# A change to a kernel

A Trainium2 kernel in raw Bass. Each change is traced through the code before it is run; then its result is given, and at the end why.

## The inputs

From the reference program:

~~~python
D_MODEL = 1024
BATCH = 1
SEQ = 256
DEPTH = 2
HEAD_DIM = 64
N_HEADS = D_MODEL // HEAD_DIM
D_MIX = N_HEADS * HEAD_DIM
H_A = N_HEADS // 2
H_B = N_HEADS - H_A
H_C = N_HEADS // 2
H_D = N_HEADS - H_C
D_FF = 256 * ((8 * D_MODEL + 3 * 256 - 1) // (3 * 256))
FFN_RES_WEIGHT = 0.5
Q_BLOCK = 128
MOBA_BLOCK = 256
MOBA_TOPK = 3
MOBA_Q_BLOCK = 64
DILATED_BRANCHES = ((128, 1), (512, 4), (2048, 16))
ROPE_THETA = 10000.0
RMS_EPS = 1e-6
N_EVEN = (DEPTH + 1) // 2
N_ODD = DEPTH // 2
DEPTH_2 = 1
NORM_EPS = 1e-6
PLE_DIM = 256
RW_HEADS = 8
RW_HEAD_DIM = 64
RW_WIDTH = RW_HEADS * RW_HEAD_DIM
RW_DECAY_LORA = 64
RW_ICLR_LORA = 64
RW_GATE_LORA = 128
RW_GN_EPS = 64e-5
RW_COLS = 3 * RW_WIDTH + 2 * RW_DECAY_LORA + 2 * RW_ICLR_LORA + RW_GATE_LORA
MLA_HEADS = 8
MLA_NOPE_DIM = 64
MLA_ROPE_DIM = 32
MLA_V_DIM = 64
MLA_QK_DIM = MLA_NOPE_DIM + MLA_ROPE_DIM
MLA_Q_RANK = 256
MLA_KV_RANK = 128
MLA_COLS = MLA_Q_RANK + MLA_KV_RANK + MLA_ROPE_DIM
N_BRANCHES = 2
def setup_inputs(seed=0):
    out = dict(first_inputs(seed))
    for name, value in second_inputs(seed + 1).items():
        if name != "x":
            out[name + "_2"] = value
    return out
def setup_inputs(seed=0):
    import zlib
    import numpy as np
    out = dict(_drawn_inputs(seed))
    spreads = {}
    factors = {'norm_ffn1': 2.891,
     'g_q_b': 7.936,
     'g_k_b': 8.0,
     'b_f': 3.716,
     'g_q_c': 6.557,
     'g_k_c': 6.888,
     'g_q_d': 8.0,
     'g_k_d': 8.0,
     'norm_ffn2': 3.442,
     'rw_w2_2': 64.0,
     'rw_a0_2': 3.967,
     'rw_k_k_2': 28.072,
     'rw_k_a_2': 8.646,
     'rw_gn_w_2': 26.584,
     'rw_gn_b_2': 64.0,
     'mla_g_qa_2': 8.0,
     'mla_g_kva_2': 5.497,
     'g_ple_2': 63.96,
     'rw_r_k_2': 5.367,
     'g_ffn_2': 8.0,
     'peer_u_2': 2.873}
    for name, (base, spread) in spreads.items():
        noise = np.random.default_rng([zlib.crc32(name.encode()), seed]).standard_normal(out[name].shape)
        drawn = base * np.exp(spread * noise) if base else spread * noise
        out[name] = __import__('jax').numpy.asarray(drawn.astype(out[name].dtype))
    for name, factor in factors.items():
        out[name] = (out[name] * factor).astype(out[name].dtype)
    return out
~~~

## The kernel

This version passes the check below. Parts that the changes do not touch are left out, as marked.

~~~python
from contextlib import ExitStack
import concourse.bass as bass
import numpy as np
from concourse import mybir
F32 = mybir.dt.float32
U32 = mybir.dt.uint32
F32R = mybir.dt.float32r
I32 = mybir.dt.int32
ACT = mybir.ActivationFunctionType
ALU = mybir.AluOpType
AX = mybir.AxisListType
P = 128
T = 256
# ... lines 14 to 99 left out
    for name, at in VEC.items():
# ... lines 101 to 108 left out
def build(nc, A, out):
    ctx = ExitStack()
    with ctx:
        sb = lambda name, shape, dt=F32: ctx.enter_context(nc.sbuf_tensor(name + "_sb", shape, dt))
        sem = lambda name: ctx.enter_context(nc.semaphore(name))
# ... lines 114 to 118 left out
        RING = 6
# ... lines 120 to 130 left out
        bank = [ctx.enter_context(nc.psum_tensor(f"bank{b}", [P, 512], F32)) for b in range(8)]
        def view(at, *shape, dt=None):
            n = int(np.prod(shape))
            assert at + n <= ARENA
            v = arena[:, at : at + n]
            if dt is not None:
                v = v.bitcast(dt)
            names = "abcde"[: len(shape)]
            if len(shape) == 1:
                return v
            return v.rearrange(f"p ({' '.join(names)}) -> p {' '.join(names)}", **{n_: s for n_, s in zip(names[1:], shape[1:])})
# ... lines 142 to 145 left out
        loaded_x, loaded_c, loaded_v = sem("loaded_x"), sem("loaded_c"), sem("loaded_v")
        slot_loaded = [sem(f"slot{i}_loaded") for i in range(RING)]
        slot_free = sem("slot_free")
        sq_ready, xn_ready = sem("sq_ready"), sem("xn_ready")
        x_ready, y_ready = sem("x_ready"), sem("y_ready")
        gu_ready, silu_ready, h_ready = sem("gu_ready"), sem("silu_ready"), sem("h_ready")
        scaled = sem("scaled")
        full = [sem(f"bank{b}_full") for b in range(8)]
        free = [sem(f"bank{b}_free") for b in range(8)]
        dve_done, act_done, pool_done = sem("dve_done"), sem("act_done"), sem("pool_done")
        named = {}
        def S(name):
            if name not in named:
                named[name] = sem(name)
            return named[name]
        SCALE = {0: 0.125, 1: 0.125, 2: 96.0 ** -0.5}
        fast = lambda name, shape, at_: nc.alloc_sbuf_tensor_at(name + "_sb", shape, F32R, offset=at_)
        hi_ready, split_ready, pair_used = sem("hi_ready"), sem("split_ready"), sem("pair_used")
        xh_ready, hraw_ready, hh_ready = sem("xh_ready"), sem("hraw_ready"), sem("hh_ready")
# ... lines 165 to 194 left out
        def place(kind, g):
            if (kind, g) in (("down", 0), ("up", 1)):
                return 3 if kind == "down" else 4
            if kind == "down":
                return 3 * g + 4 if g < GROUPS - 1 else FFN_SLOTS - 1
            return (max(3 * g - 1, 0)) + (kind == "up")
        fill_of, fills = {}, [0] * 8
        def plan(label, b):
            fills[b] += 1
            assert label not in fill_of, label
            fill_of[label] = (b, fills[b])
        def fill_begin(pe, label):
            b, n = fill_of[label]
            if n > 1:
                pe.wait_ge(free[b], n - 1)
            return bank[b]
        def fill_end(ins, label):
            ins.then_inc(full[fill_of[label][0]], 1)
        def take(eng, label):
            b, n = fill_of[label]
            eng.wait_ge(full[b], n)
            return bank[b]
        def give(ins, label):
            ins.then_inc(free[fill_of[label][0]], 1)
        def filled(eng, label):
            b, n = fill_of[label]
            eng.wait_ge(full[b], n)
        def emptied(eng, label):
            b, n = fill_of[label]
            eng.wait_ge(free[b], n)
# ... lines 225 to 227 left out
            def link(self, eng, ins):
                ins.then_inc(self.s, 1)
                self.n += 1
                eng.wait_ge(self.s, self.n)
        at = {}
# ... lines 233 to 237 left out
            at["ffn", 2 * l + 1] = k; k += 3 * GROUPS
        at["rope"] = k; k += 1
# ... lines 240 to 247 stand in the diff
        at["pg"] = k; k += 4
        split_at = [(at[phase], {"ffn": FFN_SLOTS, "qkv": QKV_SLOTS, "in2": IN2_SLOTS - IN2_FIRST if phase[1] else IN2_FIRST}[phase[0]])
# ... lines 250 to 256 left out
        slot = lambda k, *shape: ring[:, k % RING, 0 : int(np.prod(shape))].rearrange("p (k n) -> p k n", k=shape[0])
        ffn_w = [
            (A["ffn1_w_gate"][0], A["ffn1_w_up"][0], A["ffn1_w_down"][0]),
            (A["ffn2_w_gate"][0], A["ffn2_w_up"][0], A["ffn2_w_down"][0]),
            (A["ffn1_w_gate"][1], A["ffn1_w_up"][1], A["ffn1_w_down"][1]),
            (A["ffn2_w_gate"][1], A["ffn2_w_up"][1], A["ffn2_w_down"][1]),
# ... lines 263 to 265 left out
        rows = lambda w: w.rearrange("(k p) n -> p k n", p=P)
# ... lines 267 to 275 left out
        MIXT = [view(12064 + 256 * j, 256) for j in range(2)]
# ... lines 277 to 294 left out
        PAIRS = {0: (4, 5, 6, 7), 1: (4, 5, 6, 7, 0, 1, 2, 3), 2: (0, 1, 2, 3)}
# ... lines 296 to 335 left out
        def plan_soft(l, n):
            for t in range(n + 4):
# ... lines 338 to 344 left out
                if t >= 4:
                    plan(("mt", l, t - 4), 7)
        US = view(0, 15, T)
        GATES = view(3840, 16, T)
        YM = view(7936, 4, T)
        YR = view(8960, 4, T)
# ... lines 351 to 354 left out
        KR = view(14624, T)
        CQN = view(14880, 2, T)
        CKVN = view(15392, T)
        QM = view(3840, 8, T)
# ... lines 359 to 363 left out
        MIXM = [view(18720 + 256 * j, 256) for j in range(2)]
# ... lines 365 to 397 left out
        LORA = [view(8960, 512), view(9472, 512), view(8448, 512)]
        MG = view(9984, 8, T)
# ... lines 400 to 405 stand in the diff
        ACC = [view(6144, D), view(2048, D)]
        SCR = view(7168, 2, P)
# ... lines 408 to 474 left out
        for pair in range(2):
            for d in range(2):
                plan(("lw", d, pair), 2 * d + pair)
        for pair in range(2):
            for d in range(2):
                plan(("la", d, pair), 4 * (1 - d) + pair)
        for pair in range(2):
            plan(("lg", pair), 2 + pair)
# ... lines 483 to 494 left out
        for w in range(4):
# ... lines 496 to 500 left out
            for l in range(7):
                for u in range(4):
                    plan(("W", w, l, u), u)
# ... lines 504 to 509 stand in the diff
                    for u in range(4 if w < 2 else 0):
                        plan(("bkt", 4 * WAVES[w][0] + u), 4 + u)
# ... lines 512 to 517 left out
                    plan(("ST", w, u), 4 + u)
        for j in range(2):
            plan(("gmean", j), j)
# ... lines 521 to 527 stand in the diff
        for m in range(4):
            plan(("y", 2, m), m)
        plan_norm(7)
# ... lines 531 to 554 left out
        def _(sp):
            def fetch(k, dst, src, i=0, wait=True):
                if wait and k >= RING:
                    who, n = freed(k - RING)
                    sp.wait_ge(who, n + RING * i)
                sp.dma_start(dst, src).then_inc(slot_loaded[k % RING], 16)
            def ffn(f):
                gate, up, down = ffn_w[f]
                def part(kind, g, i=0):
                    k = at["ffn", f] + place(kind, g)
                    n0 = i * 512 + g * 256
                    if kind == "down":
                        fetch(k, slot(k, 2, D), down[bass.ds(n0, 256), :].rearrange("(k p) n -> p k n", p=P), i)
                    else:
                        fetch(k, slot(k, KC, 256), rows(gate if kind == "gate" else up)[:, :, bass.ds(n0, 256)], i)
# ... lines 570 to 583 left out
            def square(k0, w, n):
                for s in range(n):
                    fetch(k0 + s, slot(k0 + s, KC, 256), rows(w)[:, :, s * 256 : (s + 1) * 256])
            sp.wait_ge(loaded_x, 16)
            for l, w_in in ((0, A["w_in_ab"][0]), (1, A["w_in_cd"][0])):
                ffn(2 * l)
                for s in range(QKV_SLOTS):
                    n0 = 2 * D + 256 * s if s < 4 else QK_STEPS[s - 4] * P
                    fetch(at["qkv", l] + s, slot(at["qkv", l] + s, KC, 256), rows(w_in)[:, :, n0 : n0 + 256])
                square(at["wo", l], A["w_out"][l], 4)
                ffn(2 * l + 1)
            w2 = A["w_in_2"][0]
            fetch(at["rope"], slot(at["rope"], KC, 32), rows(w2)[:, :, 2304:2336])
            def in2(i):
                k, n0 = in2_slot(i), 256 * IN2_ORDER[i]
                fetch(k, slot(k, KC, 256), rows(w2)[:, :, n0 : n0 + 256])
            for i in range(IN2_FIRST):
                in2(i)
            k = at["mla"]
            fetch(k, slot(k, 2, 768), rows(A["mla_w_qup_2"][0]))
# ... lines 604 to 616 stand in the diff
            fetch(k, slot(k, 2, 1024), rows(A["w_ple_proj_2"][0]))
            square(at["pg"], A["w_ple_gate_2"][0], 4)
            for tb in range(2):
                for m in range(4):
                    sp.wait_ge(S("tail_xn"), KC * tail_step(9, tb) + 2 * m + 2)
                    sp.dma_start(rows(out)[:, 2 * m : 2 * m + 2, tokens_of(tb)], xn[:, 2 * m : 2 * m + 2, tokens_of(tb)])\
# ... lines 623 to 625 left out
        def _(pe):
            owed = [0]
            owed_pairs = [0]
            def mm(dst, lhsT, rhs, start, stop_, loose=False):
                return pe.matmul(dst, lhsT, rhs, start=start, stop=stop_, skip_group_check=loose)
# ... lines 631 to 634 left out
            def release(ins):
                assert not (owed[0] and owed_pairs[0])
                for n, who in ((owed, slot_free), (owed_pairs, pair_used)):
                    if n[0]:
                        ins.then_inc(who, n[0])
                        n[0] = 0
            def have(k, i=0):
                pe.wait_ge(slot_loaded[k % RING], 16 * (k // RING + 1) + 16 * i)
            def norm(n):
                dst = fill_begin(pe, ("ssq", n))
                for k in range(KC):
# ... lines 646 to 648 left out
                    if k == 0:
                        release(ins)
                fill_end(ins, ("ssq", n))
            def ffn(f, n):
                base, base_s = CHUNKS * f, SPLIT0["ffn", f]
                def gate_up(c, i):
                    b, s, g = bank[4 + c % 2], c % 2, c // 2
                    if c >= 2:
                        pe.wait_ge(scaled, base + c - 1 + 4 * i)
                    for j, kind in enumerate(("gate", "up")):
# ... lines 659 to 663 left out
                        for kk in range(KC):
# ... lines 665 to 668 left out
                            if c == 0 and j + kk == 0:
                                release(first)
# ... lines 671 to 709 left out
            def out_product(l, n_wait, src, order=range(KC)):
# ... lines 711 to 732 left out
            def soft_scores(l, i):
                pair = PAIRS[l][i]
# ... lines 735 to 781 left out
            def soft_mixed(l, i):
                b = fill_begin(pe, ("mt", l, i))
                emptied(pe, ("ov", l, i))
                src = (MIXM if l == 2 else MIXT)[i % 2]
# ... lines 786 to 840 left out
            def layer(l):
# ... lines 842 to 883 left out
                if l == 1:
                    b = fill_begin(pe, ("forget", 1))
                    pe.wait_ge(S("wf_loaded"), 16)
                    for kk in range(KC):
                        ins = mm(b[0:8, 0:T], WF[:, kk, :], xh[:, kk, :].bitcast(F32), kk == 0, False)
                        if kk == 0:
                            release(ins)
# ... lines 891 to 895 left out
                if l == 0:
# ... lines 897 to 899 left out
                    out_product(l, lambda kk: emptied(pe, ("o", 0, kk) if kk < 4 else ("mt", 0, kk - 4)), MIX)
                else:
                    soft(1, 8)
                    out_product(l, lambda kk: emptied(pe, ("mt", 1, (kk + 4) % 8)), MIX, PAIRS[1])
            def second_in():
                def rope_key():
                    have(at["rope"])
                    w = slot(at["rope"], KC, 32)
                    b = fill_begin(pe, ("u", 18))
                    for kk in range(KC):
                        pe.wait_ge(xn_ready, KC * 6 + kk + 1)
                        ins = mm(b[64:96, 0:T], w[:, kk, :], xn[:, kk, :], kk == 0, kk == KC - 1)
                        if kk == 0:
                            release(ins)
                    fill_end(ins, ("u", 18))
                    owed[0] += 1
                def chunks(i):
                    pe.wait_ge(split_ready, SPLIT0["in2", 0] + i + 1)
                    w = [part.rearrange("p (k n) -> p k n", k=KC) for part in (in2_hi(i), in2_lo(i))]
                    for half in range(2):
# ... lines 920 to 922 left out
                        for kk in range(KC):
# ... lines 924 to 927 left out
                            if kk == 0:
                                release(first)
# ... lines 930 to 941 left out
                lora()
                chunks(8)
# ... lines 944 to 950 stand in the diff
                for kk in range(KC):
                    ins = mm(b[:, 0:T], slot(k, KC, 256)[:, kk, (m % 2) * P : (m % 2 + 1) * P], xn[:, kk, :], kk == 0, kk == KC - 1)
                    if kk == 0:
                        release(ins)
                fill_end(ins, ("gate", m))
                owed[0] += m % 2
            def gates(first, last):
                for m in range(first, last):
                    gate(m)
            def latent_squares():
                pe.wait_ge(S("csq_ready"), 2)
                b = fill_begin(pe, ("mssq", 0))
                release(mm(b[:, 0:T], C("ones", P), TMPM[:, 0, :], True, False))
# ... lines 964 to 966 left out
            def queries_keys():
                kq = at["mla"]
                wq, wkv = slot(kq, 2, 768), slot(kq + 1, 1, 1024)
                have(kq)
                pe.wait_ge(S("cn_ready"), 3)
                for h in range(8):
                    b = fill_begin(pe, ("mq", h))
                    for kk in range(2):
                        ins = mm(b[0:96, 0:T], wq[:, kk, h * 96 : h * 96 + 96], CQN[:, kk, :], kk == 0, kk == 1)
                        if h + kk == 0:
                            release(ins)
                    fill_end(ins, ("mq", h))
                owed[0] += 1
                have(kq + 1)
# ... lines 981 to 983 left out
            def turns():
                for j in range(5):
                    b = fill_begin(pe, ("mrot", j))
                    if j < 4:
                        emptied(pe, ("mq", 2 * j))
                        emptied(pe, ("mq", 2 * j + 1))
                        src = QM[64:96, 2 * j : 2 * j + 2, :].rearrange("p a b -> p (a b)")
                    else:
                        emptied(pe, ("u", 18))
                        src = KR[64:96, :]
                    for n0 in range(0, 512 if j < 4 else T, T):
                        ins = mm(b[64:96, n0 : n0 + T], C("turn_mla", 32)[64:96, :], src[:, n0 : n0 + T], True, True)
                        if j + n0 == 0:
                            release(ins)
                    fill_end(ins, ("mrot", j))
            def lora():
# ... lines 1000 to 1002 left out
                for j, name in enumerate(("lw", "la")):
                    for pair in range(2):
                        b = [fill_begin(pe, (name, d, pair)) for d in range(2)]
                        for half in range(2):
                            cols = slice((2 * pair + half) * P, (2 * pair + half + 1) * P)
                            for d in range(2):
                                ps = slice(64 * d, 64 * d + 64)
                                ins = mm(b[d][:, half * T : (half + 1) * T], LORA[j][ps, cols], US[ps, 12 + j, :], True, True)
                                if j + pair + half + d == 0:
                                    release(ins)
                                if half:
                                    fill_end(ins, (name, d, pair))
                for pair in range(2):
                    b = fill_begin(pe, ("lg", pair))
                    for half in range(2):
                        hp = 2 * pair + half
                        ins = mm(b[:, half * T : (half + 1) * T], LORA[2][:, hp * P : (hp + 1) * P], US[:, 14, :], True, True)
                    fill_end(ins, ("lg", pair))
            def key_squares():
                for j in range(2):
                    b = fill_begin(pe, ("kkss", j))
                    pe.wait_ge(S("kksq_ready"), 1)
                    for i in range(2):
                        ins = mm(b[:, i * T : (i + 1) * T], C("heads", P), KQ[:, 2 * j + i, :], True, True)
                        if j + i == 0:
                            release(ins)
                    fill_end(ins, ("kkss", j))
            def values():
                wkv = slot(at["mla"] + 1, 1, 1024)
# ... lines 1032 to 1035 left out
                owed[0] += 1
            def latent():
                pe.wait_ge(S("mrope_ready"), 2)
# ... lines 1039 to 1044 stand in the diff
                    pe.wait_ge(S("shifted"), 3)
                    b = fill_begin(pe, ("vtm", j))
                    for i in range(2):
                        ins = pe.transpose(b[:, i * P : (i + 1) * P], US[:, 8 + 2 * half + i, c * P : (c + 1) * P], ident)
                        if j + i == 0:
                            release(ins)
                    fill_end(ins, ("vtm", j))
                gates(0, 6)
                pe.wait_ge(S("bonus_in_ready"), 1)
                for j in range(2):
# ... lines 1055 to 1060 stand in the diff
                    for u in range(4):
                        j = 4 * d + u
                        for e in range(2):
                            ps = slice(64 * e, 64 * e + 64)
                            b = fill_begin(pe, ("gram", w, u, e))
                            ar = AR[ps, j, c, :, :].rearrange("p a b -> p (a b)")
# ... lines 1067 to 1070 left out
                    for l in range(7):
# ... lines 1072 to 1110 left out
                        for u in range(4):
                            b = fill_begin(pe, ("TT", w, l, u))
                            emptied(pe, ("W", w, l, u))
                            for e in range(2):
# ... lines 1115 to 1117 left out
                                for ps in HALF:
                                    mm(b[ps, HALF[e]], TNTT[u][ps, 1, e, :], WW[u][ps, e, :], True, True)
# ... lines 1120 to 1125 stand in the diff
                        emptied(pe, ("TT", w, 6, u))
                        for e in range(2):
# ... lines 1128 to 1152 left out
                for name in ("gmean", "gvar"):
                    if name == "gvar":
                        gate(15)
                    for j in range(2):
# ... lines 1157 to 1161 left out
                            pe.wait_ge(S("ysq_ready"), 1)
                        src = YR if name == "gmean" else sq
# ... lines 1164 to 1186 stand in the diff
                    b = fill_begin(pe, ("sc", h))
                    emptied(pe, ("pq", 2 * h))
# ... lines 1189 to 1194 left out
                def query(m):
                    h, c = m // 2, m % 2
                    k = at["wq"] + h
                    if c == 0:
                        have(k)
                    b = fill_begin(pe, ("pq", m))
                    for kk in range(KC):
                        if m == 0:
                            pe.wait_ge(xn_ready, KC * 7 + kk + 1)
                        ins = mm(b[:, 0:T], slot(k, KC, 256)[:, kk, c * P : (c + 1) * P], xn[:, kk, :], kk == 0, kk == KC - 1)
                        if kk == 0:
                            release(ins)
                    fill_end(ins, ("pq", m))
                    if c == 1:
                        owed[0] += 1
                        scores(h)
                def tokens():
                    for j in range(4):
                        b = fill_begin(pe, ("htok", j))
                        for i in range(4):
                            ins = pe.transpose(b[:, i * P : (i + 1) * P], xn[:, 4 * (j % 2) + i, (j // 2) * P : (j // 2 + 1) * P], ident)
                            if j + i == 0:
                                release(ins)
                        fill_end(ins, ("htok", j))
                def projection(first):
                    k = at["pp"]
                    if first == 0:
                        have(k)
                        pe.wait_ge(S("p_loaded"), 16)
                    for m in range(first, first + 4):
                        b = fill_begin(pe, ("pp", m))
                        for kk in range(2):
                            ins = mm(b[:, 0:T], slot(k, 2, 1024)[:, kk, m * P : (m + 1) * P], PIN[:, kk, :], kk == 0, kk == 1)
                            if m + kk == first:
                                release(ins)
                        fill_end(ins, ("pp", m))
                    owed[0] += first == 4
# ... lines 1232 to 1310 left out
        def _(act):
            chain = Chain(act_done)
            act.dma_start(xT[:, :, :], rows(A["xT"])).then_inc(loaded_x, 16)
            act.dma_start(con[:, 0:NFIRST], A["con"][:, 0:NFIRST]).then_inc(loaded_c, 16)
            act.dma_start(vec[:, :], A["vec"]).then_inc(loaded_v, 16)
# ... lines 1316 to 1318 left out
            def high(f, kind, g, i=0):
# ... lines 1320 to 1324 left out
                act.activation(whi(f, kind, g), ring[:, k % RING, :], ACT.Copy).then_inc(hi_ready, 1)
            def high_qkv(l, s):
# ... lines 1327 to 1330 left out
                act.activation(qhi(s), ring[:, k % RING, :], ACT.Copy).then_inc(hi_ready, 1)
            def high_in2(s):
# ... lines 1333 to 1336 left out
                act.activation(in2_hi(s), ring[:, k % RING, :], ACT.Copy).then_inc(hi_ready, 1)
            def norm(n):
# ... lines 1339 to 1344 left out
                if n <= 5:
                    name, c0 = norm_g[n]
                    for m in range(4):
                        residual_done(act, n, [m])
                        for k in (2 * m, 2 * m + 1):
                            act.activation(xh[:, k, :], xT[:, k, :], ACT.Copy, scale=V(name, c0 + k)).then_inc(xh_ready, 1)
# ... lines 1351 to 1358 left out
            def root(n):
                if n == 6:
                    high_in2(0)
                src = take(act, ("ssq", n))
# ... lines 1363 to 1365 left out
            def ffn(f, n):
# ... lines 1367 to 1373 left out
                def chunk(c, i=0):
# ... lines 1375 to 1378 left out
                    act.activation(HH[:, c % 2, :], h, ACT.Copy).then_inc(hh_ready, 1)
                    for kind, g in splits_after(c):
                        high(f, kind, g, i)
                    if c == 2 and f == 0:
                        act.dma_start(con[:, NFIRST:NCON], A["con"][:, NFIRST:NCON]).then_inc(S("masks_loaded"), 16)
                        act.dma_start(WF, rows(A["w_in_cd"][0])[:, :, 3 * D : 3 * D + 8]).then_inc(S("wf_loaded"), 16)
                        act.dma_start(small[0:8, 40:41], A["b_f"].rearrange("a n -> n a")).then_inc(S("bf_loaded"), 16)
# ... lines 1386 to 1398 left out
            def soft_exp(l, i):
                for e in range(2):
                    j = (2 * i + e) % 6
                    if l == 2:
                        act.wait_ge(S("max_ready"), 2 * i + e + 1)
                        src, dst = take(act, ("s", l, i, e)), PR2[j]
# ... lines 1405 to 1428 left out
            def stick_keep(p):
                zl = [ZL[2 * (p % 2) + e] for e in range(2)]
                for e in range(2):
                    act.wait_ge(S("z_ready"), 2 * p + e + 1)
                    act.activation(zl[e], bank[fill_of["z", 0, p, e][0]][:, 0:384], ACT.Abs).then_inc(S("abs_ready"), 1)
# ... lines 1434 to 1489 left out
            def second_in():
                for k in range(KC):
                    act.wait_ge(xn_ready, KC * 6 + k + 1)
                    act.activation(x2h[:, k, :], xn[:, k, :], ACT.Copy).then_inc(S("x2h_ready"), 1)
                high_in2(1)
                act.dma_start(LORA[0], A["rw_w2_2"][0].rearrange("d l n -> (d l) n")).then_inc(S("lora_loaded"), 16)
                act.dma_start(LORA[1], A["rw_a2_2"][0].rearrange("d l n -> (d l) n")).then_inc(S("lora_loaded"), 16)
                act.dma_start(LORA[2], A["rw_g2_2"][0]).then_inc(S("lora_loaded"), 16)
# ... lines 1498 to 1530 left out
                for h in range(8):
                    b = take(act, ("mq", h))
                    give(act.activation(QM[0:96, h, :], b[0:96, 0:T], ACT.Copy), ("mq", h))
                for h in range(8):
                    b = take(act, ("mk", h))
                    give(act.activation(KM[0:64, h, :], b[0:64, 0:T], ACT.Copy), ("mk", h))
# ... lines 1537 to 1546 left out
                for name, to in (("lw", None), ("la", RATE)):
                    for pair in range(2):
                        for d in range(2):
                            b = take(act, (name, d, pair))
                            for half in range(2):
                                j, cols = 4 * d + 2 * pair + half, b[:, half * T : (half + 1) * T]
# ... lines 1553 to 1557 left out
                            give(ins, (name, d, pair))
                for pair in range(2):
                    b = take(act, ("lg", pair))
                    give(act.activation(G2[pair][:, :, :], b[:, 0:512].rearrange("p (a t) -> p a t", a=2), ACT.Copy), ("lg", pair))
                chunks(8)
                act.preload_act_table_set("natural_log_exp_and_others")
                for j in range(2):
                    b = take(act, ("mv", j))
                    give(act.activation(VM[:, j, :, 0:HD], b[:, 0:512].rearrange("p (a c) -> p a c", a=8), ACT.Copy), ("mv", j))
            def gates(ms):
                for m in ms:
                    b = take(act, ("gate", m))
                    give(act.activation(GATES[:, m, :], b[:, 0:T], ACT.Copy), ("gate", m))
            def latent():
# ... lines 1572 to 1577 left out
                def factors(d):
                    if d == 0:
                        act.wait_ge(S("rest_ready"), 1)
                        for e in range(2):
                            for pair in range(2):
                                emptied(act, ("la", e, pair))
                    for j in range(4 * d, 4 * d + 4):
# ... lines 1585 to 1590 stand in the diff
                act.wait_ge(S("decay_ready"), 1)
                for d, (q, q_in, s) in enumerate(((CF, CE, -DECAY), (CE, CF, DECAY))):
# ... lines 1593 to 1598 left out
                for hp in range(4):
                    act.activation(sq[:, hp, :], US[:, hp, :], ACT.Copy, scale=V("rw_r_k_2", hp)).then_inc(S("rk_ready"), 1)
                act.wait_ge(S("rate_ready"), 2)
                for j in range(4):
                    b = take(act, ("vtm", j))
                    give(act.activation(VTM[:, j // 2, (j % 2) * T : (j % 2 + 1) * T], b[:, 0:T], ACT.Copy), ("vtm", j))
                gates(range(0, 6))
                for w, (d, c) in enumerate(WAVES):
                    for u in range(4):
                        emptied(act, ("gram", w, u, 0))
                        emptied(act, ("gram", w, u, 1))
                        for ps in HALF:
                            act.activation(NC[u][ps, :, :], M4[u][ps, :, 0, ps], ACT.Copy).then_inc(S("blocks_ready"), 1)
                    gates(WAVE_GATES[w])
                    for u in range(4):
                        b = take(act, ("X", w, u))
                        give(act.activation(XX[u], b[:, 0:P], ACT.Copy), ("X", w, u))
                    if w == 0:
                        act.wait_ge(S("bonus_in_ready"), 1)
                    for j in range(4 * d, 4 * d + 4 if w < 2 else 0):
                        b = take(act, ("bkt", j))
                        give(act.activation(BKTM[:, j, :, :], b[:, 0:T].rearrange("p (k n) -> p k n", k=2), ACT.Copy), ("bkt", j))
                    for l in range(1, 7):
                        ps = HALF[1 - d] if l == 6 else slice(0, P)
# ... lines 1623 to 1628 stand in the diff
                act.preload_act_table_set("natural_log_exp_and_others")
                for j in range(2):
                    emptied(act, ("gmean", j))
                act.activation(sq[:, 0:4, :], YR, ACT.Square).then_inc(S("ysq_ready"), 1)
# ... lines 1633 to 1640 left out
                gates([15])
                act.preload_act_table(ACT.Sigmoid)
# ... lines 1643 to 1651 stand in the diff
                def query_out(m):
                    b = take(act, ("pq", m))
                    give(act.activation(QP[:, m % 4, :], b[:, 0:T], ACT.Copy), ("pq", m))
# ... lines 1655 to 1659 left out
                    act.activation(SC[0][:, 2 * h : 2 * h + 2, :], sc[:, 0, :, :], ACT.Copy)
                    give(act.activation(SC[1][:, 2 * h : 2 * h + 2, :], sc[:, 1, :, :], ACT.Copy), ("sc", h))
                def sums_out(tb):
                    act.wait_ge(S("v_used"), 128 * (tb + 1))
                    for half in range(2):
                        act.activation(ACC[tb][:, 512 * half : 512 * half + 512], bank[2 * tb + half][:, :],
                                       ACT.Copy).then_inc(S("sums_out"), 1)
# ... lines 1667 to 1684 left out
                for m in range(2 * FIRST_HEADS):
                    query_out(m)
                    if m == 1:
                        for j in range(4):
                            b = take(act, ("htok", j))
                            give(act.activation(HTOK[:, j // 2, (j % 2) * 512 : (j % 2 + 1) * 512], b[:, 0:512], ACT.Copy), ("htok", j))
                for u, (tb, h) in enumerate(UNITS):
# ... lines 1692 to 1700 left out
                    for e in range(0, 16, 2 if u == 15 else 1):
# ... lines 1702 to 1719 left out
                        act.activation(DG[q % ND], ident, ACT.Copy, scale=WT[:, tb, 16 * h + e : 16 * h + e + 1]).then_inc(S("diag_ready"), 1)
# ... lines 1721 to 1747 left out
        def _(dve):
# ... lines 1749 to 1856 left out
                give(dve.tensor_copy(dst[:, PAIRS[l][i], :], b[:, 0:T]), ("mt", l, i))
# ... lines 1858 to 2062 left out
            def recurrence():
# ... lines 2064 to 2090 left out
                for w, (d, c) in enumerate(WAVES):
# ... lines 2092 to 2121 left out
                    for u in range(4):
                        b = take(dve, ("O", w, u))
                        y = YR[:, u, c * P : (c + 1) * P]
# ... lines 2125 to 2137 left out
                for j in range(2):
                    b = take(dve, ("gmean", j))
                    ys = flat(YR[:, 2 * j : 2 * j + 2, :])
# ... lines 2141 to 2145 left out
                link(dve.tensor_tensor(YR, YR, sq[:, 4:8, :], ALU.mult))
                for hp in range(4):
                    ins = dve.tensor_scalar(YR[:, hp, :], YR[:, hp, :], V("rw_gn_w_2", hp), V("rw_gn_b_2", hp), ALU.mult, ALU.add)
                link(ins)
                link(dve.tensor_tensor(YR, YR, US[:, 0:4, :], ALU.add))
                for pair in range(2):
                    emptied(dve, ("lg", pair))
                dve.tensor_tensor(YR[:, 0:2, :], YR[:, 0:2, :], G2[0][:, :, :], ALU.mult).then_inc(S("y_rw_ready"), 1)
# ... lines 2154 to 2167 stand in the diff
                for r in range(2):
                    src = scratch if r else scores
                    lo = slice(8 * r, 8 * r + 8)
                    for j in range(n):
                        ins = dve.max(vals[j][:, lo], src[j])
                    link(ins)
                    for j in range(n):
                        ins = dve.max_index(idx[j][:, lo], vals[j][:, lo], src[j])
                        if r == 0:
                            ins = dve.match_replace(scratch[j], vals[j][:, lo], src[j], -3.0e38)
# ... lines 2178 to 2182 left out
            def best_sums(tb, heads):
# ... lines 2184 to 2192 left out
                for half, (op, m) in enumerate(((ALU.logical_shift_right, 4), (ALU.bitwise_and, 15))):
# ... lines 2194 to 2212 left out
            def experts():
# ... lines 2214 to 2232 left out
                def normed(n, tb):
                    name, c0 = norm_g[n]
                    dve.wait_ge(S("tail_rstd"), tail_step(n, tb) + 1)
                    for k in range(KC):
                        dve.scalar_tensor_tensor(out=xn[:, k, tokens_of(tb)], in0=xT[:, k, tokens_of(tb)], scalar=V(name, c0 + k),
                                                 in1=rstd[:, tokens_of(tb)], op0=ALU.mult, op1=ALU.mult).then_inc(S("tail_xn"), 1)
# ... lines 2239 to 2250 left out
                for u, (tb, h) in enumerate(UNITS):
                    for e in range(16):
# ... lines 2253 to 2262 left out
                        if u == 12 and e == 2:
                            normed(8, 0)
                        if u == 15 and e == 2:
                            side(0)
                        if u + 2 < 16:
                            if e == 5:
                                emptied(dve, ("sc", UNITS[u + 2][1]))
                                best_keys(UNITS[u + 2][0], [UNITS[u + 2][1]])
                            if e == 9:
# ... lines 2272 to 2277 stand in the diff
                    if e == 1:
                        dve.wait_ge(S("u_used"), 256)
# ... lines 2280 to 2288 left out
                dve.wait_ge(S("v_summed"), 8)
                dve.wait_ge(S("v_used"), 248)
# ... lines 2291 to 2297 stand in the diff
                normed(9, 1)
            for l in range(2):
# ... lines 2300 to 2310 left out
        def _(pool):
# ... lines 2312 to 2337 left out
            pool.dma_start(POS[64:96, :], A["positions"].partition_broadcast(32)).then_inc(S("pos_loaded"), 16)
# ... lines 2339 to 2342 left out
            for w, (d, c) in enumerate(WAVES):
# ... lines 2344 to 2388 left out
    take = lambda name: np.ascontiguousarray(np.asarray(inputs[name]))
# ... lines 2390 to 2410 left out
~~~

## The check

Each version is built for the chip and then run in the instruction-level simulator with its race detector on. The run must end, and the outputs must be finite and agree with the reference within bounds. A version can fail by a data race, a semaphore race, a deadlock, NaN or inf, wrong values, a read of memory that it has not written, or a refusal by the build. The simulator fills memory that was never written with NaN and refuses most reads of bytes that still belong to an earlier tile.

## Change 1, to the kernel above

~~~diff
--- before.py
+++ after.py
@@ -240,8 +240,13 @@
         at["in2", 0] = k; k += IN2_FIRST
         at["mla"] = k; k += 2
         at["in2", 1] = k; k += IN2_SLOTS - IN2_FIRST
-        at["gates"] = k; k += 8
-        at["br"] = k; k += 4
+        for s in range(5):
+            at["gates", s] = k; k += 1
+        at["br", 0] = k; k += 1
+        for s in range(5, 8):
+            at["gates", s] = k; k += 1
+        for s in range(1, 4):
+            at["br", s] = k; k += 1
         at["wo", 2] = k; k += 4
         at["wq"] = k; k += 8
         at["pp"] = k; k += 1
@@ -400,6 +405,8 @@
         MT = view(12032, 8, T)
         WAVES = [(0, 0), (1, 1), (0, 1), (1, 0)]
         WAVE_GATES = [(6, 7, 8), (9, 10), (11, 12), (13, 14)]
+        WAVE_BRANCH = [(0, 1), (2, 3), (4,), (5,)]
+        MTW = view(2048, 6, T)
         HTOK = view(0, 2, D)
         SC = [view(2048, 16, P), view(4096, 16, P)]
         QP = view(6144, 4, T)
@@ -504,6 +511,8 @@
                 if l:
                     for u in range(4):
                         plan(("TT", w, l, u), 4 + u)
+                    for m in WAVE_BRANCH[w][l - 5 : l - 4] if l >= 5 else ():
+                        plan(("br", 1, m), 3)
                 else:
                     for u in range(4):
                         plan(("X", w, u), u)
@@ -521,7 +530,7 @@
         plan(("gate", 15), 4)
         for j in range(2):
             plan(("gvar", j), 2 + j)
-        for m in range(8):
+        for m in (6, 7):
             plan(("br", 1, m), 4 + m % 4)
         for m in range(8):
             plan(("br", 0, m), m % 4)
@@ -604,13 +613,19 @@
             fetch(k + 1, slot(k + 1, 1, 1024), rows(A["mla_w_kvup_2"][0]))
             for i in range(IN2_FIRST, IN2_SLOTS):
                 in2(i)
-            for s in range(8):
-                k = at["gates"] + s
+            def gate_weights(s):
+                k = at["gates", s]
                 fetch(k, slot(k, KC, 256), rows(w2)[:, :, 2336 + 256 * s : 2592 + 256 * s])
-            k = at["br"]
-            for j, w in enumerate((A["w_br_mla_2"][0], A["w_br_rwkv_2"][0])):
-                for s in range(2):
-                    fetch(k + 2 * j + s, slot(k + 2 * j + s, 4, 512), rows(w)[:, :, s * 512 : (s + 1) * 512])
+            def branch_weights(s):
+                k, w = at["br", s], (A["w_br_mla_2"][0], A["w_br_rwkv_2"][0])[s // 2]
+                fetch(k, slot(k, 4, 512), rows(w)[:, :, s % 2 * 512 : (s % 2 + 1) * 512])
+            for s in range(5):
+                gate_weights(s)
+            branch_weights(0)
+            for s in range(5, 8):
+                gate_weights(s)
+            for s in range(1, 4):
+                branch_weights(s)
             square(at["wo", 2], A["w_out_2"][0], 4)
             square(at["wq"], A["peer_w_q_2"][0], 8)
             k = at["pp"]
@@ -944,7 +959,7 @@
                 key_squares()
                 values()
             def gate(m):
-                k = at["gates"] + m // 2
+                k = at["gates", m // 2]
                 if m % 2 == 0:
                     have(k)
                 b = fill_begin(pe, ("gate", m))
@@ -1039,6 +1054,19 @@
                 for h in (4, 5, 6, 7):
                     emptied(pe, ("mk", h))
                 soft(2, 4)
+            def branch_part(branch, m):
+                src = YM if branch else YR
+                k = at["br", 2 * (1 - branch) + m // 4]
+                b = fill_begin(pe, ("br", branch, m))
+                if m % 4 == 0:
+                    have(k)
+                for kk in range(4):
+                    ins = mm(b[:, 0:T], slot(k, 4, 512)[:, kk, (m % 4) * P : (m % 4 + 1) * P], src[:, kk, :], kk == 0, kk == 3)
+                    if kk == 0:
+                        release(ins)
+                fill_end(ins, ("br", branch, m))
+                if m % 4 == 3:
+                    owed[0] += 1
             def recurrence():
                 for j in range(4):
                     c, half = j // 2, j % 2
@@ -1055,6 +1083,8 @@
                     b = fill_begin(pe, ("bonus", j))
                     fill_end(mm(b[:, 0:512], C("heads", P), US[:, 4 + 2 * j : 6 + 2 * j, :].rearrange("p a b -> p (a b)"), True, True),
                              ("bonus", j))
+                for pair in range(4):
+                    emptied(pe, ("mt", 2, pair))
                 for w, (d, c) in enumerate(WAVES):
                     if w < 2:
                         pe.wait_ge(S("ops_ready"), d + 1)
@@ -1120,6 +1150,8 @@
                                 for ps in HALF:
                                     ins = mm(b[ps, P + e * HD : P + (e + 1) * HD], WW[u][ps, e, :], TNTT[u][ps, 1, e, :], True, True)
                             fill_end(ins, ("TT", w, l, u))
+                        for m in WAVE_BRANCH[w][l - 5 : l - 4] if l >= 5 else ():
+                            branch_part(1, m)
                     for u in range(4):
                         b = fill_begin(pe, ("U", w, u))
                         emptied(pe, ("X", w, u))
@@ -1164,23 +1196,11 @@
                         fill_end(mm(b[:, 0:512], C("heads", P), src[:, 2 * j : 2 * j + 2, :].rearrange("p a b -> p (a b)"), True, True),
                                  (name, j))
             def branches_out():
-                for pair in range(4):
-                    emptied(pe, ("mt", 2, pair))
-                for branch, src in ((1, YM), (0, YR)):
-                    if branch == 0:
-                        pe.wait_ge(S("y_rw_ready"), 2)
-                    for m in range(8):
-                        k = at["br"] + 2 * (1 - branch) + m // 4
-                        b = fill_begin(pe, ("br", branch, m))
-                        if m % 4 == 0:
-                            have(k)
-                        for kk in range(4):
-                            ins = mm(b[:, 0:T], slot(k, 4, 512)[:, kk, (m % 4) * P : (m % 4 + 1) * P], src[:, kk, :], kk == 0, kk == 3)
-                            if kk == 0:
-                                release(ins)
-                        fill_end(ins, ("br", branch, m))
-                        if m % 4 == 3:
-                            owed[0] += 1
+                for m in (6, 7):
+                    branch_part(1, m)
+                pe.wait_ge(S("y_rw_ready"), 2)
+                for m in range(8):
+                    branch_part(0, m)
                 out_product(2, lambda kk: pe.wait_ge(S("merged"), kk + 1), MG)
             def experts():
                 def scores(h):
@@ -1585,6 +1605,9 @@
                         act.activation(KD[:, j, :], RATE[:, j, :], ACT.Identity, bias=REST[:, j % 4 : j % 4 + 1],
                                        scale=V("rw_k_a_2", j % 4)).then_inc(S("factor_ready"), 1)
                 soft(2, 4, {1: key_roots, 4: lambda: factors(0), 5: lambda: factors(1)})
+            def branch_out(m):
+                b = take(act, ("br", 1, m))
+                give(act.activation(MTW[:, m, :] if m < 6 else MT[:, m, :], b[:, 0:T], ACT.Copy), ("br", 1, m))
             def recurrence():
                 for u in range(4):
                     emptied(act, ("mt", 2, u))
@@ -1623,6 +1646,8 @@
                         for u in range(4):
                             b = take(act, ("W", w, l, u))
                             give(act.activation(WW[u][ps, :, :].rearrange("p a b -> p (a b)"), b[ps, 0:P], ACT.Copy), ("W", w, l, u))
+                        for m in WAVE_BRANCH[w][l - 5 : l - 4] if l >= 5 else ():
+                            branch_out(m)
                     for u in range(4):
                         b = take(act, ("U", w, u))
                         give(act.activation(UU[u], b[:, 0:P], ACT.Copy), ("U", w, u))
@@ -1643,9 +1668,8 @@
                 for m in (14, 15):
                     emptied(act, ("gate", m))
                 act.activation(GATES, GATES, ACT.Sigmoid).then_inc(S("gates_ready"), 1)
-                for m in range(8):
-                    b = take(act, ("br", 1, m))
-                    give(act.activation(MT[:, m, :], b[:, 0:T], ACT.Copy), ("br", 1, m))
+                for m in (6, 7):
+                    branch_out(m)
                 act.dma_start(PIN, rows(A["pT"])).then_inc(S("p_loaded"), 16)
                 act.dma_start(KEYS, A["sub_keys_t"].rearrange("h d k -> d h k")).then_inc(S("keys_loaded"), 16)
             def experts():
@@ -2154,14 +2178,16 @@
                 dve.tensor_tensor(YR[:, 2:4, :], YR[:, 2:4, :], G2[1][:, :, :], ALU.mult).then_inc(S("y_rw_ready"), 1)
             def branches_out():
                 dve.wait_ge(S("gates_ready"), 1)
-                for m in range(4, 8):
+                emptied(dve, ("br", 1, 5))
+                link(dve.tensor_tensor(MTW, MTW, GATES[:, 8:14, :], ALU.mult))
+                for m in (6, 7):
                     emptied(dve, ("br", 1, m))
-                link(dve.tensor_tensor(MT, MT, GATES[:, 8:16, :], ALU.mult))
+                link(dve.tensor_tensor(MT[:, 6:8, :], MT[:, 6:8, :], GATES[:, 14:16, :], ALU.mult))
                 for m in range(8):
                     b = take(dve, ("br", 0, m))
                     give(dve.tensor_tensor(MG[:, m, :], GATES[:, m, :], b[:, 0:T], ALU.mult), ("br", 0, m))
                     emptied(dve, ("br", 0, m))
-                    dve.tensor_tensor(MG[:, m, :], MG[:, m, :], MT[:, m, :], ALU.add).then_inc(S("merged"), 1)
+                    dve.tensor_tensor(MG[:, m, :], MG[:, m, :], (MTW if m < 6 else MT)[:, m, :], ALU.add).then_inc(S("merged"), 1)
                 residual(("y", 2))
             def top16(scores, scratch, vals, idx):
                 n = len(scores)
@@ -2272,6 +2298,7 @@
                                 best_sums(UNITS[u + 2][0], [UNITS[u + 2][1]])
                                 rows_of(u + 2)
                 weights(15)
+                normed(9, 0)
                 for e in range(1, 16, 2):
                     n = 240 + e
                     w = WT[:, 1, 16 * 7 + e : 16 * 7 + e + 1]
@@ -2291,7 +2318,6 @@
                 for half in range(2):
                     cols = slice(512 * half, 512 * half + 512)
                     dve.tensor_tensor(ACC[1][:, cols], VSUM[:, cols], bank[2 + half][:, :], ALU.add).then_inc(S("sums_out"), 1)
-                normed(9, 0)
                 back(1)
                 normed(8, 1)
                 side(1)
~~~

### Trace

1. Hunks in diff order.
- Slot indices: `at["gates", s]` and `at["br", s]` interleave as g0..g4, br0, g5..g7, br1..br3, twelve places as before.
- `WAVE_BRANCH` and `MTW = view(2048, 6, T)`, arena columns 2048..3583.
- Plan: `("br", 1, 0..5)` go to bank 3 after the TT plans of layers 5 and 6. `("br", 1, 6)` and `("br", 1, 7)` stay on banks 6 and 7.
- SP: fetches reordered.
- PE: `gate` index, new `branch_part`, three hooks (mt waits before the waves, branch parts in the waves, short `branches_out`).
- ACT: `branch_out` into `MTW` or `MT`, in the waves and after.
- DVE: two gate multiplies, `MTW` or `MT` in the merge.
- DVE: `normed(9, 0)` moves from after the last VSUM adds to just after `weights(15)`.

2. Slot order against release order. Let g0 be place 0: br0 is 5, g5..g7 are 6..8, br1..br3 are 9..11. PE owes a slot when a gate has odd m, and a branch slot at `m % 4 == 3`. Trips: `gates(0, 6)` frees g0, g1, g2. Wave 0 has gates 6, 7, 8: frees g3. Wave 1 has gates 9, 10: frees g4. Its parts 2, 3 come at l=5 and l=6, so br0 is freed at the end of layer 6. Wave 2: gate 11 frees g5. Wave 3: gate 13 frees g6. Gate 15 in `gvar` frees g7. Part 7 frees br1, then branch 0 frees br2 and br3. This is 0,1,...,11, provided gate 9 is issued before part 3. The line that issues the wave gates on PE is left out; wave 1's ACT call `gates(WAVE_GATES[w])` stands before its X takes, and banks are drained in that order, so gate 9 comes before part 3 unless ACT would already stall.

3. Can a fetch starve? br0 at place 5 waits for place -1, the last in2 slot, long used. br1 at place 9 waits for place 3, owed at gate 7 and attached to gate 8's first matmul by `release`, still in wave 0. `have(at["br", 1])` runs in wave 2 at m=4. br3 at place 11 waits for place 5, owed after part 3 and attached to the next released matmul; gate 11 in wave 2 is one at the latest. Both precede the use. SP issues 6, 7, 8 before 9, and these wait for places 0, 1, 2. No cycle.

4. Is the waiting value right when two slots come close? `have(k)` waits for `16 * (k // RING + 1)` on `slot_loaded[k % RING]`, and SP fetches in increasing k. The order in SP (`gate_weights` 0..4, `branch_weights(0)`, 5..7, 1..3) equals the `at` order. `branch_weights(s)` picks MLA for s 0, 1 and RWKV for s 2, 3; PE reads `2 * (1 - branch) + m // 4`: branch 1 gives 0, 1, branch 0 gives 2, 3. Columns `s % 2 * 512` agree. Closed.

5. Bank 3 fill numbers. Planned per wave: ..., W(5,3), br, W(6,3), br, then the later fills. PE issues W of layer l, TT of layer l, then `branch_part`, then the next layer. For waves 2 and 3 the slice `[l - 5 : l - 4]` gives (4,) or (5,) at l=5 and () at l=6, the same expression in all three places. ACT does W(5, 0..3), `branch_out`, W(6, ...). The order agrees in plan, PE and ACT.

6. Could the insertion deadlock? Part m on PE waits for free[3] from W(w,5,3), which ACT gives before its take of the part. PE has already waited for `emptied(pe, ("W", w, l, u))` in TT. W(6,3) waits for the part's give, next in ACT's order after W(5). DVE's TT drain needs nothing from the part. No circle.

7. Does bank 3 have to keep W across layers? W(l) is a new fill, and ACT copies it to `WW[u]`, which TT reads from SBUF. After layer 0, `plan(("X", w, u), u)` already puts another fill into banks 0..3 between W(0) and W(1). The W matmuls' flags for layers 1..6 are left out, so persistence in PSUM is not excluded by print, though the X fill makes it unlikely. The part itself starts with kk == 0 and clears bank 3's bits, as the Trainium skill's PSUM page describes for the first matmul of a group; no group is open there, since W has been drained.

8. `MTW` bytes. `US = view(0, 15, T)`, so columns 2048..3583 are US rows 8..13. Rows 12, 13 feed `lora`, drained long before. Rows 8..11 are read by the vtm transposes; ACT takes all vtm fills before wave 0. Does the bonus product read rows 8..11 later? The final add uses `US[:, 0:4, :]`, so the product is formed earlier; its DVE lines are left out. Bonus fills precede the waves, and the waves use banks 0..3 and 4..7, so the bonus bank must be given before PE refills it in wave 0, ahead of layer 5. A product reading the bank and v together would therefore be ordered before ACT's first `MTW` write through free, PE and full. A hidden view of recurrence scratch over 2048..3583 cannot be ruled out; its placement lines are left out.

9. After the waves: `SC[0]` starts at 2048 and `ACC[1]` too, both in experts. Queries wait for xn of norm 7, which follows `residual(("y", 2))`, which follows `merged` from every DVE add. All `MTW` reads precede them. `GATES` at 3840 does not meet `MTW`.

10. YM reads. `emptied(pe, ("mt", 2, pair))` for pairs 0..3 now stands before the waves, after `soft(2, 4)` on PE. YM at 7936..8959 had to survive to the old place after recurrence, so earlier reads see the same values.

11. DVE merge. `emptied(dve, ("br", 1, 5))` waits for bank 3's count, which includes parts 0..4 on the same bank. Parts 6 and 7 have their own waits on banks 6 and 7. Gate rows: 8:14 for six rows, 14:16 for `MT[:, 6:8]`. Both multiplies are linked, so the same-engine read-after-write that the Trainium skill's Vector page warns of has its semaphore. All operands are SBUF except the one PSUM read of branch 0. `gates_ready` follows the full sigmoid. Closed.

12. `release` asserts that pairs and slots are not owed together. `owed_pairs` belongs to products before the recurrence, and recurrence only owes slots. The first gates already passed through release before the waves. Closed.

13. `normed(9, 0)`. Order of calls stays (8,0), (9,0), (8,1), (9,1), so the counts on `tail_xn` that SP waits on keep their meaning. It overwrites xn of block 0, whose norm-8 values feed the gate of `side(0)`, at unit 15, e == 2, earlier on DVE. It reads xT after that same residual.

14. Can its wait `tail_rstd >= tail_step(9, 0) + 1` block? DVE now waits before its odd expert sums of unit 15. If ACT's root for (9, 0) stood behind work that needs those sums, there would be a cycle. ACT's diagonals need only `weights(15)`, which precedes on DVE, and PE's freed buffers; but row buffers drained by DVE's odd sums could hold back later gathers. The ACT, PE and Pool lines that place the root are left out. `side(0)` occurs with thirteen dot products still to go, so ACT and PE have room to do the root within unit 15. No printed line closes a cycle.

15. Weighing. Slot order, bank counts, waits and merge operands all close. Open from missing lines: recurrence scratch over US rows 8..13, and the root's place for the moved norm. The riskiest new access is ACT's write of `MTW` over v, closed for the transposes by ACT's vtm takes and for the bonus by the bank reuse. Were a fault to appear, the moved wait in step 14 (deadlock) would be the first candidate. The forecast is that the version passes.

Verdict before the run: it passes the check (chance of passing: 77 in 100).

### Result

The version passed the check. It also gave the right result on a Trainium2 chip.

## Why change 1 passed

A near version failed with a data race:

~~~text
PsumBankConflict: PSUM bank conflict (core 0): DVE READ(bank7) and the earlier PE WRITE(bank7) both use PSUM bank 7, partitions 64-95, and nothing orders them: the earlier instruction is PE instruction #8964 and engine DVE is only synchronized with PE instructions through #8960.
Prior Instruction I-6995 :  PE Matmult out=[dt.float32@bank7_set+256:[[512, 128], [1, 256]]] in=[dt.float32@arena_sb_set+8704:[[28416, 128], [1, 256]], dt.float32@ring_sb_set+3584:[[12288, 128], [1, 128]]] start_tensor_calc=False stop_tensor_calc=True tile_size=(128, 128) tile_position=(0, 0)  update:S[bank8_full]++1
[cut]
~~~

From that version to this one:

~~~diff
--- before.py
+++ after.py
@@ -151,7 +151,6 @@
         gu_ready, silu_ready, h_ready = sem("gu_ready"), sem("silu_ready"), sem("h_ready")
         scaled = sem("scaled")
-        bank.append(bank[7][:, 256:512])
-        full = [sem(f"bank{b}_full") for b in range(9)]
-        free = [sem(f"bank{b}_free") for b in range(9)]
+        full = [sem(f"bank{b}_full") for b in range(8)]
+        free = [sem(f"bank{b}_free") for b in range(8)]
         dve_done, act_done, pool_done = sem("dve_done"), sem("act_done"), sem("pool_done")
         named = {}
@@ -200,5 +199,5 @@
                 return 3 * g + 4 if g < GROUPS - 1 else FFN_SLOTS - 1
             return (max(3 * g - 1, 0)) + (kind == "up")
-        fill_of, fills = {}, [0] * 9
+        fill_of, fills = {}, [0] * 8
         def plan(label, b):
             fills[b] += 1
@@ -514,5 +513,5 @@
                         plan(("TT", w, l, u), 4 + u)
                     for m in WAVE_BRANCH[w][l - 5 : l - 4] if l >= 5 else ():
-                        plan(("br", 1, m), 8)
+                        plan(("br", 1, m), 3)
                 else:
                     for u in range(4):
@@ -1090,6 +1089,4 @@
                     if w < 2:
                         pe.wait_ge(S("ops_ready"), d + 1)
-                    if w:
-                        emptied(pe, ("br", 1, WAVE_BRANCH[w - 1][-1]))
                     for u in range(4):
                         j = 4 * d + u
~~~

The riskiest choice is where the MLA branch parts go in PSUM while the recurrence is using all its banks. `plan(("br", 1, m), 3)` makes each part an ordinary fill of bank 3. `fill_begin` makes PE wait on `free[3]` for the previous fill, which at layers 5 and 6 is `("W", w, l, 3)`. ACT gives that fill after its copy, and ACT also drains the part through `branch_out`. The next fill of bank 3 then waits for that give.

The near version planned the parts on index 8, an alias made by `bank[7][:, 256:512]` with semaphores of its own. PE waited only on bank 8's count, although the memory was bank 7. Its message shows a part's last matmul: arena offset 8704 is `YM` at kk = 3, and the update is `bank8_full`. PE instruction #8964 is four past #8960, as a part's four matmuls would be. The colliding DVE read is likely the drain of `("TT", w, 5, 3)`, planned on 4 + 3 = 7.

The old `emptied(pe, ("br", 1, WAVE_BRANCH[w - 1][-1]))` guarded only the start of the next wave. The deciding rule is in the message and in the Trainium skill's PSUM page: two engines must not use one bank and quadrant at once, even at disjoint columns.

The trace in hindsight. The forecast was right. Steps 5 and 6 decided it: plan, PE and ACT agree on bank 3's order, and each part waits for the W drain. Step 2 rested on the left-out PE line that issues the wave gates. Step 7 rested on left-out W matmul flags, step 8 on unprinted scratch placement and the DVE bonus lines, and steps 13 and 14 on unprinted lines around norm 9. The pass settles in the simulator that these neither race nor deadlock and that the values hold. The separate chip run, also correct, supports this. The closing ranking named `MTW` as the riskiest access and did not name a bank shared by two readers as a danger.

To carry over. When a matmul is inserted into a pipeline that already fills every PSUM bank, check that its fill goes through the full and free counts of the physical bank it occupies, not those of an alias of half the bank.
